# A change to a kernel

A Trainium2 kernel in raw Bass. Each change is traced through the code before it is run; then its result is given, and at the end why.

## The inputs

From the reference program:

~~~python
D_MODEL = 1024
BATCH = 1
SEQ = 256
DEPTH = 2
N_MIXERS = 2
SB_HEADS = 16
SB_HEAD_DIM = D_MODEL // SB_HEADS
Q_BLOCK = 128
RET_HEADS = 8
RET_QK_DIM = D_MODEL // RET_HEADS
RET_V_DIM = 2 * RET_QK_DIM
RET_CHUNK = 128
ROPE_BASE = 10000.0
N_EXPERTS = 16
N_GROUPS = 4
EXPERTS_PER_GROUP = N_EXPERTS // N_GROUPS
TOP_K = 2
D_EXPERT = D_MODEL // 2
N_SB = (DEPTH + 1) // 2
N_RET = DEPTH // 2
DEEPNORM_ALPHA = (2 * DEPTH) ** 0.25
DEEPNORM_BETA = (8 * DEPTH) ** -0.25
LN_EPS = 1e-5
DEPTH_2 = 1
SSM_WIDTH = D_MODEL // 2
SSM_GROUP = 16
SSM_GROUPS = SSM_WIDTH // SSM_GROUP
SSM_STATE = 64
DT_MIN = 1e-3
DT_MAX = 1e-1
ATTN_HEADS = 8
ATTN_KV_HEADS = 2
HEAD_DIM = 64
ATTN_WIDTH = ATTN_HEADS * HEAD_DIM
IDX_HEADS = 8
IDX_DIM = 32
TOPK_MAX = 256
ROPE_THETA = 10000.0
NEG_BIG = -1e30
PEER_HEADS = 8
PEER_KEYS = 128
PEER_EXPERTS = PEER_KEYS * PEER_KEYS
PEER_KEY_DIM = 128
PEER_TOPK = 16
PEER_CHUNK = 128
NORM_EPS = 1e-6
IN_WIDTH = sum(IN_SPLITS)
_drawn_inputs = setup_inputs
def setup_inputs(seed=0):
    out = dict(first_inputs(seed))
    for name, value in second_inputs(seed + 1).items():
        if name != "x":
            out[name + "_2"] = value
    return out
def setup_inputs(seed=0):
    import zlib
    import numpy as np
    out = dict(_drawn_inputs(seed))
    spreads = {}
    factors = {'ret_gn_g': 2.8,
     'a_re_2': 200.0,
     'norm_f_g_2': 22.945,
     'a_im_2': 30.376,
     'log_dt_2': 30.824,
     'b_re_2': 37.92,
     'b_im_2': 37.152,
     'c_re_2': 35.232,
     'c_im_2': 38.168}
    for name, (base, spread) in spreads.items():
        noise = np.random.default_rng([zlib.crc32(name.encode()), seed]).standard_normal(out[name].shape)
        drawn = base * np.exp(spread * noise) if base else spread * noise
        out[name] = __import__('jax').numpy.asarray(drawn.astype(out[name].dtype))
    for name, factor in factors.items():
        out[name] = (out[name] * factor).astype(out[name].dtype)
    return out
~~~

## The kernel

This version passes the check below. Parts that the changes do not touch are left out, as marked.

~~~python
from contextlib import ExitStack
import concourse.bass as bass
import numpy as np
from concourse import mybir
from concourse.alu_op_type import AluOpType as ALU
F32 = mybir.dt.float32
BF16 = mybir.dt.bfloat16
I32 = mybir.dt.int32
F32R = mybir.dt.float32r
U32 = mybir.dt.uint32
ACT = mybir.ActivationFunctionType
AX = mybir.AxisListType
P = 128
T = 256
TT = T // P
D = 1024
KD = D // P
CHUNK = 4096
COLS = CHUNK // KD
# ... lines 20 to 24 left out
SB_HEADS = 16
SB_DIM = D // SB_HEADS
# ... lines 27 to 46 left out
FIRST_MODS = [(0, p) for p in range(MODS)] + [(1, p) for p in range(MODS)] + [(2, p) for p in range(SPLIT_K)]
LATER_MODS = [(2, p) for p in range(SPLIT_K, MODS)] + [(3, p) for p in range(MODS)]
# ... lines 49 to 53 left out
class Core:
# ... lines 55 to 59 left out
        self.bank = ctx.enter_context(nc.psum_tensor("bank", [P, 8, 512], F32))
# ... lines 61 to 75 left out
    def sb(self, name, shape, dt=F32):
        return self.ctx.enter_context(self.nc.sbuf_tensor(name, shape, dt))
    def sem(self, name):
        self.stage_sems.append(self.nc.alloc_semaphore(name))
        return self.stage_sems[-1]
# ... lines 81 to 84 left out
class Chain:
    def __init__(self, eng, sem):
        self.eng, self.sem, self.n = eng, sem, 0
    def step(self, ins):
        self.n += 1
        ins.then_inc(self.sem, 1)
        return ins
    def settle(self):
        self.eng.wait_ge(self.sem, self.n)
# ... lines 94 to 103 left out
    K.fetched = max(K.fetched, upto)
def wait_chunk(pe, K, n):
    pe.wait_ge(K.landed[n % RING], 16 * (n // RING + 1))
def feature_product(pe, K, n, xT, bank0, slot=None, land=None):
# ... lines 108 to 116 left out
def token_product(pe, K, n, xT, banks, cols=COLS, kt=KD, start=True, stop=True):
    wait_chunk(pe, K, n)
    w = K.ring[:, n % RING, 0:kt * cols].rearrange("p (k c) -> p k c", k=kt)
    for tt in range(TT):
        for k in range(kt):
            last = pe.matmul(banks[tt], xT[:, k, tt * P:(tt + 1) * P], w[:, k, :],
                             start=(start and k == 0), stop=(stop and k == kt - 1))
    last.then_inc(K.chunk_used, 1)
class SplitProducts:
    Q = 4
    def __init__(self, K, scope, name, n0, x=None, x_done=False):
        split = lambda n, shape: scope.enter_context(K.nc.sbuf_tensor(f"{name}_{n}", [P] + shape, F32R))
        self.K, self.n0 = K, n0
        self.w_hi, self.w_lo = split("w_hi", [self.Q, KD * P]), split("w_lo", [self.Q, KD * P])
        self.x_done = x_done
        self.x_hi, self.x_lo = x or (split("x_hi", [KD, T]), split("x_lo", [KD, T]))
        self.hi_made, self.lo_made, self.used, self.x_high, self.x_low = (
            K.sem(f"{name}_{s}") for s in ("w_high", "w_low", "w_used", "x_high", "x_low"))
    def quarter(self, n, q, by_columns):
# ... lines 136 to 138 left out
        return w.rearrange("p (q k c) -> p q k c", q=self.Q, k=2)[:, q, :, :]
    def shaped(self, w, q, by_columns):
        return w[:, q, :].rearrange("p (k c) -> p k c", k=KD if by_columns else 2)
    def high_x(self, act):
        act.activation(self.x_hi[:], self.K.hT[:], ACT.Copy).then_inc(self.x_high, 1)
    def low_x(self, dve):
        dve.wait_ge(self.x_high, 1)
        dve.tensor_tensor(self.x_lo[:], self.K.hT[:], self.x_hi[:].bitcast(F32), ALU.subtract).then_inc(self.x_low, 1)
    def high_quarter(self, act, n, q, by_columns):
        if q == 0:
            act.wait_ge(self.K.landed[n % RING], 16 * (n // RING + 1))
        done = self.Q * (n - self.n0) + q
        if done >= self.Q:
            act.wait_ge(self.used, done - self.Q + 1)
        act.activation(self.shaped(self.w_hi, q, by_columns), self.quarter(n, q, by_columns),
                       ACT.Copy).then_inc(self.hi_made, 1)
    def high(self, act, n, by_columns):
        for q in range(self.Q):
            self.high_quarter(act, n, q, by_columns)
    def low(self, pool, n, by_columns):
        for q in range(self.Q):
            pool.wait_ge(self.hi_made, self.Q * (n - self.n0) + q + 1)
            pool.tensor_tensor(self.shaped(self.w_lo, q, by_columns), self.quarter(n, q, by_columns),
                               self.shaped(self.w_hi, q, by_columns).bitcast(F32), ALU.subtract).then_inc(self.lo_made, 1)
    def feature_product(self, pe, n, bank0):
        if not self.x_done:
            pe.wait_ge(self.x_low, 1)
        for q in range(self.Q):
            pe.wait_ge(self.lo_made, self.Q * (n - self.n0) + q + 1)
            out = self.K.bank[:, bank0 + q // 2, (q % 2) * T:(q % 2 + 1) * T]
            high, low = (self.shaped(w, q, True) for w in (self.w_hi, self.w_lo))
            for k in range(KD):
                pe.matmul(out, high[:, k, :], self.x_hi[:, k, :], start=(k == 0), stop=False)
                pe.matmul(out, high[:, k, :], self.x_lo[:, k, :], start=False, stop=False)
                last = pe.matmul(out, low[:, k, :], self.x_hi[:, k, :], start=False, stop=(k == KD - 1))
            last.then_inc(self.used, 1)
        pe.wait_ge(self.used, self.Q * (n - self.n0 + 1))
        pe.sem_inc(self.K.chunk_used, 1)
    def token_quarter(self, pe, n, q, banks, x=None, part=0, start=True, stop=True):
        x_hi, x_lo = x or (self.x_hi, self.x_lo)
        pe.wait_ge(self.lo_made, self.Q * (n - self.n0) + q + 1)
        high, low = (self.shaped(w, q, False) for w in (self.w_hi, self.w_lo))
        for tt in range(TT):
            for k2 in range(2):
                k, mine = 2 * q + k2, slice(tt * P, (tt + 1) * P)
                pe.matmul(banks[tt], x_hi[:, part + k, mine], high[:, k2, :], start=(start and k == 0), stop=False)
# ... lines 185 to 190 stand in the diff
    def token_product(self, pe, n, banks):
        for q in range(self.Q):
            self.token_quarter(pe, n, q, banks)
        self.retire(pe, n)
def first_buffers(K, scope):
    sb = lambda n, shape, dt=F32: scope.enter_context(K.nc.sbuf_tensor(n, shape, dt))
    K.hT = sb("hT", [P, KD, T])
    K.mod = sb("mod", [P, 3 * D])
    K.ring = sb("ring", [P, RING, CHUNK])
    K.c_row = sb("c_row", [P, D])
    K.mods, K.mod_bias = sb("mods", [P, 4, MODS]), sb("mod_bias", [P, 4, MODS])
    K.ln_cols, K.cols = sb("ln_cols", [P, 2, 4, KD]), sb("cols", [P, 2, KD])
    K.router, K.router_b = sb("router", [P, KD, EXPERTS]), sb("router_b", [P, EXPERTS])
def split_buffers(K, scope):
    K.x_hi, K.x_lo = (scope.enter_context(K.nc.sbuf_tensor(f"x_{n}", [P, KD, T], F32R)) for n in ("hi", "lo"))
class Modulations:
    def __init__(self, K, scope, name, blocks, slots):
        self.K, self.blocks, self.slots = K, blocks, slots
        self.ring = scope.enter_context(K.nc.sbuf_tensor(f"{name}_mod_ring", [P, slots, D], F32))
        self.junk = K.mod[:, D:2 * D].bitcast(BF16).rearrange("p (b k) -> p b k", b=2)
        self.landed = [K.sem(f"{name}_mod_in{i}") for i in range(slots)]
        self.used = K.sem(f"{name}_mod_used")
    def fetch(self, sp, first, last):
        for b in range(first, last):
            if b >= self.slots:
                sp.wait_ge(self.used, b - self.slots + 1)
            row, p = self.blocks[b]
            sp.dma_start(self.ring[:, b % self.slots, :], self.K.A["ada_t"][row, p]).then_inc(self.landed[b % self.slots], 16)
    def fold(self, dve, first, last):
        c_wide = self.K.bank[:, 6:8, :].rearrange("p b c -> p (b c)")
        for b in range(first, last):
            row, p = self.blocks[b]
            dve.wait_ge(self.landed[b % self.slots], 16 * (b // self.slots + 1))
            if b >= 2:
                dve.wait_ge(self.used, b - 1)
            dve.tensor_tensor_reduce(out=self.junk[:, b % 2, :], in0=self.ring[:, b % self.slots, :], in1=c_wide, scale=1.0, scalar=0.0,
                                     op0=ALU.mult, op1=ALU.add, accum_out=self.K.mods[:, row, p:p + 1]).then_inc(self.used, 1)
def norm_columns(dve, c, K, norm, row):
    c.do(dve.tensor_tensor(K.mods[:, row, 0:SPLIT_K], K.mods[:, row, 0:SPLIT_K], K.mod_bias[:, row, 0:SPLIT_K], ALU.add))
    shift, scale = (K.mods[:, row, i:SPLIT_K:2] for i in range(2))
    c.step(dve.tensor_tensor(K.cols[:, 0, :], K.ln_cols[:, 0, norm, :], scale, ALU.mult))
    c.do(dve.tensor_tensor(K.cols[:, 1, :], K.ln_cols[:, 1, norm, :], scale, ALU.mult))
    c.do(dve.tensor_tensor(K.cols[:, 1, :], K.cols[:, 1, :], shift, ALU.add))
class GateRow:
    def __init__(self, K, name, row, banks):
        self.K, self.row, self.banks = K, row, banks
        self.column, self.diagonal, self.made, self.taken = (
            K.sem(f"{name}_gate_{s}") for s in ("column", "diagonal", "made", "taken"))
        self.diag = K.mod[:, 0:D].rearrange("p (k f) -> p k f", k=KD)
    def vector(self, dve):
        gate = self.K.mods[:, self.row, SPLIT_K:MODS]
        dve.tensor_tensor(gate, gate, self.K.mod_bias[:, self.row, SPLIT_K:MODS], ALU.add).then_inc(self.column, 1)
    def scalar_diagonal(self, act):
        act.wait_ge(self.column, 1)
        for k in range(KD):
            gate = self.K.mods[:, self.row, SPLIT_K + k:SPLIT_K + k + 1]
            act.activation(self.diag[:, k, :], self.K.ident, ACT.Copy, scale=gate).then_inc(self.diagonal, 1)
    def tensor(self, pe):
        pe.wait_ge(self.diagonal, KD)
        for i in range(2):
            pe.matmul(self.K.bank[:, self.banks + i, :], self.K.ones_neg, self.diag[:, 4 * i:4 * i + 4, :], start=True,
                      stop=True).then_inc(self.made, 1)
    def scalar_take(self, act):
        for i in range(2):
            act.wait_ge(self.made, i + 1)
            act.activation(self.K.mod[:, 2 * D + i * 512:2 * D + (i + 1) * 512], self.K.bank[:, self.banks + i, :], ACT.Copy,
                           scale=-1.0).then_inc(self.taken, 1)
def turn_tokens(pe, K, h, h_ready, turned):
# ... lines 259 to 263 left out
    last.then_inc(turned, 1)
def evacuate_turned(act, K, turned, evac):
    act.wait_ge(turned, 1)
    for b in range(4):
        act.activation(K.hT[:, 2 * b:2 * b + 2, :], K.bank[:, (6 + b) % 8, :].rearrange("p (k t) -> p k t", k=2),
                       ACT.Copy).then_inc(evac, 1)
def router_logits(pe, K, norm, tt):
    pe.wait_ge(norm.h_first, tt + 1)
    pe.wait_ge(norm.h_second, tt + 1)
    for k in range(KD):
        pe.matmul(K.bank[:, 0, tt * EXPERTS:(tt + 1) * EXPERTS], K.hT[:, k, tt * P:(tt + 1) * P], K.router[:, k, :],
                  start=(k == 0), stop=(k == KD - 1))
class LayerNorm:
    def __init__(self, K, scope, name, s, split=False, last=False, by_half=False):
        self.K, self.s, self.split, self.last, self.by_half = K, s, split, last, by_half
# ... lines 279 to 281 left out
        self.y_made, self.chain, self.var_ready, self.std_ready, self.x_ready, self.turned = (
            K.sem(f"{name}_norm_{n}") for n in ("y_made", "dve", "var", "std", "x_ready", "turned"))
        self.h_first, self.h_second, self.x_high = (K.sem(f"{name}_norm_{n}") for n in ("h_first", "h_second", "x_high"))
    def tensor_turn(self, pe, tt):
        for half in range(2):
# ... lines 287 to 290 left out
            last.then_inc(self.turned, 1)
    def scalar_std(self, act, tt):
        act.wait_ge(self.var_ready, tt + 1)
        act.activation(self.std[:, tt:tt + 1], self.mv[:, tt, 1:2], ACT.Sqrt, bias=self.eps[:]).then_inc(self.std_ready, 1)
    def scalar_take(self, act, tt):
        K, mine = self.K, slice(tt * P, (tt + 1) * P)
        act.wait_ge(self.turned, 2 * tt + 1)
        for k in range(4):
            last = act.activation(K.hT[:, k, mine], K.bank[:, 4 + 2 * tt, k * P:(k + 1) * P], ACT.Identity,
                                  bias=K.cols[:, 1, k:k + 1], scale=K.cols[:, 0, k:k + 1])
        last.then_inc(self.h_first, 1)
        if self.split:
            for half, ready in ((0, self.h_first), (1, self.h_second)):
                act.wait_ge(ready, tt + 1)
                ks = slice(4 * half, 4 * half + 4)
                act.activation(K.x_hi[:, ks, mine], K.hT[:, ks, mine], ACT.Copy).then_inc(self.x_high, 1)
    def start(self, dve):
        self.c = Chain(dve, self.chain)
        self.c.step(dve.memset(self.eps[:], LN_EPS))
    def vector_half(self, dve, n, tt, half):
        K, c, s, cols = self.K, self.c, self.s, slice(half * 512, (half + 1) * 512)
        dve.wait_ge(self.y_made, n + 1)
        c.do(dve.tensor_tensor(s[:, tt, cols], K.bank[:, 2 * (1 - half) + tt if self.by_half else 2 * tt + half, :], K.mod[:, 2 * D + half * 512:2 * D + (half + 1) * 512],
                               ALU.mult))
        c.do(dve.scalar_tensor_tensor(s[:, tt, cols], K.x[:, tt, cols], ALPHA, s[:, tt, cols], ALU.mult, ALU.add))
        c.do(dve.bn_stats(self.stats[:, tt, half, :], s[:, tt, cols]))
    def vector_var(self, dve, tt):
        dve.bn_aggr(self.mv[:, tt, :], self.stats[:, tt, :, :]).then_inc(self.var_ready, 1)
    def vector_norm(self, dve, tt):
        K, c, s = self.K, self.c, self.s
        dve.wait_ge(self.std_ready, tt + 1)
        c.do(dve.reciprocal(self.std[:, tt:tt + 1], self.std[:, tt:tt + 1]))
        for half in range(2):
            cols = slice(half * 512, (half + 1) * 512)
            dve.tensor_scalar(K.x[:, tt, cols], s[:, tt, cols], self.mv[:, tt, 0:1], self.std[:, tt:tt + 1], ALU.subtract,
                              ALU.mult).then_inc(self.x_ready, 1)
    def vector_take(self, dve, tt):
        K, c, mine = self.K, self.c, slice(tt * P, (tt + 1) * P)
        dve.wait_ge(self.turned, 2 * tt + 2)
        for k in range(4, KD):
            last = dve.tensor_scalar(K.hT[:, k, mine], K.bank[:, 5 + 2 * tt, (k - 4) * P:(k - 3) * P], K.cols[:, 0, k:k + 1],
                                     K.cols[:, 1, k:k + 1], ALU.mult, ALU.add)
        last.then_inc(self.h_second, 1)
        if self.split:
            for half in range(2):
                dve.wait_ge(self.x_high, 2 * tt + half + 1)
                ks = slice(4 * half, 4 * half + 4)
                c.step(dve.tensor_tensor(K.x_lo[:, ks, mine], K.hT[:, ks, mine], K.x_hi[:, ks, mine].bitcast(F32), ALU.subtract))
def affine_rows(sp, K, norm, g_row, b_row, rows_in):
    sp.dma_start(g_row, K.A["ln_g"][norm:norm + 1, :].to_broadcast([P, D])).then_inc(rows_in, 16)
    sp.dma_start(b_row, K.A["ln_b"][norm:norm + 1, :].to_broadcast([P, D])).then_inc(rows_in, 16)
def stick_breaking_stage(K):
    nc = K.nc
    n0 = START["sb_in"]
    W = T + P
    act_done, dve_done, q_zeroed, zeroed = (K.sem(f"sb_{s}") for s in ("act_done", "dve_done", "q_zeroed", "v_zeroed"))
    with ExitStack() as stage:
        sb = lambda n, s: stage.enter_context(nc.sbuf_tensor(f"sb_{n}", s, F32))
        oT = sb("oT", [P, KD, T])
        mods = Modulations(K, stage, "sb", FIRST_MODS, 6)
        heads = stage.enter_context(ExitStack())
        sb = lambda n, s: heads.enter_context(nc.sbuf_tensor(f"sb_{n}", s, F32))
        qz = sb("qz", [P, SB_HEADS, T])
        kT = sb("kT", [P, KD, T])
        vz = sb("vz", [P, TT, SB_HEADS, P])
# ... lines 356 to 373 stand in the diff
                    fetch_chunks(sp, K, n0 + j + 1 + RING)
                mods.fetch(sp, HEAD_MODS, HEAD_MODS + mods.slots)
            @block.gpsimd
# ... lines 377 to 386 stand in the diff
                pe.wait_ge(K.loaded, 32)
                for k in range(KD):
# ... lines 389 to 397 stand in the diff
                    if j < 4:
                        products.feature_product(pe, n0 + j, b)
                    else:
                        products.token_product(pe, n0 + j, [K.bank[:, b + tt, :] for tt in range(TT)])
            def empty(eng, i, done):
                def scaled(out, src, scale):
                    if i == 0:
                        return eng.activation(out, src, ACT.Copy, scale=scale)
                    return eng.tensor_scalar(out, src, scale, None, ALU.mult)
                eng.wait_ge(q_zeroed, 1)
                for j in range(6):
                    if i == 0 and j < 5:
                        products.high(eng, n0 + j + 1, j + 1 < 4)
                    if j == 4:
                        eng.wait_ge(zeroed, 1)
# ... lines 413 to 418 stand in the diff
                        scaled(kT[:, c:c + 2, :], src.rearrange("p (c t) -> p c t", c=2), 1.0).then_inc(done, 1)
                        continue
                    for half in range(2):
                        lo = half * SB_DIM
# ... lines 423 to 429 stand in the diff
                            last = scaled(vz[:, i, head:head + 7:2, lo:lo + SB_DIM], heads_v[:, :, half, :], 1.0)
                    last.then_inc(done, 1)
            @block.scalar
            def _(act):
                act.dma_start(K.consts[:], K.A["consts"]).then_inc(K.loaded, 16)
                act.dma_start(K.x[:], K.A["x_tokens"]).then_inc(K.loaded, 16)
                act.dma_start(K.ln_cols[:], K.A["ln_cols"]).then_inc(K.small_loaded, 16)
                act.dma_start(K.router[:], K.A["router_w"]).then_inc(K.small_loaded, 16)
                act.dma_start(K.router_b[:], K.A["router_b"].to_broadcast([P, EXPERTS])).then_inc(K.small_loaded, 16)
# ... lines 439 to 450 stand in the diff
                empty(act, 0, act_done)
            @block.vector
            def _(dve):
                c = Chain(dve, chain)
# ... lines 455 to 469 stand in the diff
                                       "a_masked", "o_made", "o_done"))
        act_chain = K.sem("sb_act")
        with nc.Block() as block:
            NB = 3
            zabs, soft_b, sp_b, a_b = (sb(n, [P, NB, W]) for n in ("zabs", "softb", "spb", "ab"))
            zbank = lambda h: K.bank[:, h % 2, 0:W]
            sbank = lambda h: K.bank[:, 2 + h % 2, 0:W]
            def diagonal(buf):
                return buf.rearrange("p (b q) -> p b q", q=P)[:, 0:3:2, :]
            @block.sync
            def _(sp):
                mods.fetch(sp, HEAD_MODS + mods.slots, REST + mods.slots)
            @block.tensor
            def _(pe):
                def scores(h, out, tile, stop):
                    if tile == 0:
                        return pe.matmul(out[:, 0:T], kT[:, h // 2, 0:P], qz[:, h, :], start=True, stop=stop)
                    return pe.matmul(out[:, T:W], kT[:, h // 2, P:T], qz[:, h, P:T], start=True, stop=stop)
                for i in range(SB_HEADS + 3):
                    if i < SB_HEADS:
                        if i >= 2:
                            pe.wait_ge(sp_made, i - 1)
                        scores(i, zbank(i), 0, True)
                        scores(i, zbank(i), 1, True).then_inc(z_made, 1)
# ... lines 494 to 505 left out
                    if h >= 0:
                        pair, a = h // 2, a_b[:, h % NB, :]
                        out = K.bank[:, 4 + pair % 2, 0:T]
                        if h % 2 == 0 and pair >= 2:
                            pe.wait_ge(o_done, pair - 1)
# ... lines 511 to 517 left out
            def _(dve):
                mods.fold(dve, HEAD_MODS, HEAD_MODS + 2)
                for i in range(SB_HEADS + 4):
                    h = i - 1
                    if 0 <= h < SB_HEADS:
# ... lines 523 to 527 left out
                        mods.fold(dve, HEAD_MODS + 2 + h, HEAD_MODS + 3 + h)
# ... lines 529 to 533 left out
            def _(act):
                act.preload_act_table_set("natural_log_exp_and_others")
                for i in range(SB_HEADS + 1):
                    if i < SB_HEADS:
# ... lines 538 to 544 left out
                        act.activation(soft_b[:, i % NB, :], zabs[:, i % NB, :], ACT.Ln, bias=1.0).then_inc(soft, 1)
# ... lines 546 to 565 left out
        with ExitStack() as scope, nc.Block() as block:
# ... lines 567 to 569 left out
            chain = K.sem("sb_out_dve")
            @block.sync
            def _(sp):
                mods.fetch(sp, REST + mods.slots, len(FIRST_MODS))
                fetch_chunks(sp, K, next_start("sb_out") + RING)
            @block.tensor
            def _(pe):
                def product(tt, dh):
# ... lines 578 to 583 left out
                    if tt == TT - 1:
                        pe.wait_ge(norm.y_made, 2 * tt + dh + 1)
                        pe.sem_inc(K.chunk_used, 1)
# ... lines 587 to 604 left out
            def _(dve):
                c = Chain(dve, chain)
                dve.wait_ge(mods.used, REST)
# ... lines 608 to 625 left out
def moe_stage(K, layer):
    nc = K.nc
    name = f"moe{layer}"
    n0, n_end = START[name], next_start(name)
    s_ = lambda s: K.sem(f"{name}_{s}")
    exp_ready, exp_made, group_ready, ranks_made, weights_ready, flag_ready = (
        s_(s) for s in ("exp_ready", "exp_made", "group", "ranks", "weights", "flag"))
    silu_done, prod_done, hidden_done, chain, spread, copied = (
        s_(s) for s in ("silu", "prod", "hidden", "dve", "spread", "copied"))
    with ExitStack() as stage:
# ... lines 636 to 642 left out
        rows_in, scaled, x_made, h_turned, h_made = (s_(s) for s in ("rows_in", "scaled", "x_made", "h_turned", "h_made"))
# ... lines 644 to 648 left out
        Q = 4
        split = lambda n, shape: stage.enter_context(nc.sbuf_tensor(f"{name}_{n}", [P] + shape, F32R))
        w_hi, w_lo = split("w_hi", [Q, CHUNK // Q]), split("w_lo", [Q, CHUNK // Q])
# ... lines 652 to 666 left out
        def route(dve, c):
# ... lines 668 to 673 left out
            dve.tensor_tensor(pr[:], lg[:], bc(col[:, 0, :], EXPERTS), ALU.subtract).then_inc(exp_ready, 1)
# ... lines 675 to 701 left out
            dve.tensor_tensor(col[:, 4, :], top[:, :, 1], top[:, :, 0], ALU.subtract).then_inc(exp_ready, 1)
# ... lines 703 to 717 left out
        def combine(dve, c):
# ... lines 719 to 724 left out
            dve.sem_inc(weights_ready, 1)
        made, spread_w, hot_ready, wide_ready, gathered, slots_h, slots_l = (
            s_(s) for s in ("made", "spread_w", "hot_ready", "wide", "gathered", "slots_h", "slots_l"))
        hi_done, lo_done, q_used, turned, hid_h, hid_l, taken = (
# ... lines 729 to 737 left out
        def tensor_gathered(pe):
            pe.sem_inc(q_used, Q)
            pe.wait_ge(hot_ready, TT)
            pe.wait_ge(h_made, 4)
            pe.wait_ge(gate.taken, 2)
            def gather(i):
                for k in range(KD):
                    for tt in range(TT):
                        if i is None:
                            one = hot[:, tt, 0, :]
                        else:
                            one = hot[:, tt, bass.ds(i + 1, 1), :].rearrange("p o s -> p (o s)")
                        last = pe.matmul(K.bank[:, 2 + k // 4, k % 4 * P:(k % 4 + 1) * P], h[:, tt, k * P:(k + 1) * P],
                                         one, start=(tt == 0), stop=(tt == 1))
# ... lines 752 to 764 left out
            def quarters(c, product):
                for q in range(Q):
                    pe.wait_ge(lo_done, Q * c[1] + (Q * c[0] + q + 1))
                    product(q, w_hi[:, q, :], w_lo[:, q, :]).then_inc(q_used, 1)
            def up_product(i, r, m):
                def product(q, high, low):
                    for k in (2 * q, 2 * q + 1):
                        x_high, x_low = slots_hi[:, k * P:(k + 1) * P], slots_lo[:, k * P:(k + 1) * P]
                        cols = slice(k % 2 * COLS, (k % 2 + 1) * COLS)
# ... lines 774 to 778 left out
            def turn_hidden(e):
# ... lines 780 to 782 left out
                last.then_inc(turned, 1)
            def down_product(c, e, r):
                def product(q, high, low):
                    x_high, x_low = hid_hi[:, q * P:(q + 1) * P], hid_lo[:, q * P:(q + 1) * P]
# ... lines 787 to 827 left out
        def scalar_gathered(act):
            def high(c, after=None):
                at = n0 + c[0]
                for q in range(Q):
                    if q == 0:
                        act.wait_ge(K.landed[at % RING], 16 * (at // RING + 1) if isinstance(c[1], int) else
                                    16 * (3 * PER_GROUP // RING) * c[2] + 16 * (at // RING + 1))
                    act.wait_ge(q_used, Q * c[1] + (Q * c[0] + q + 1))
                    act.activation(w_hi[:, q, :], K.ring[:, at % RING, q * CHUNK // Q:(q + 1) * CHUNK // Q],
                                   ACT.Copy).then_inc(hi_done, 1)
                    if after and q in after:
                        after[q]()
            def of(i, r, m):
                return chunk(i, r, m) + (i,)
            def slots_high(i):
                act.wait_ge(gathered, 1 if i is None else i + 2)
                act.activation(slots_hi[:], K.bank[:, 2:4, :].rearrange("p b c -> p (b c)"), ACT.Copy).then_inc(slots_h, 1)
            def hidden_high(e):
                act.wait_ge(turned, e)
                act.activation(hid_hi[:], K.bank[:, 4, :], ACT.Copy).then_inc(hid_h, 1)
            def silu_gate(i, r, e):
                c = chunk(i, r, 0)
                act.wait_ge(q_used, Q * c[1] + (Q * c[0] + 2 * Q))
# ... lines 851 to 853 left out
            def take(g, done):
                act.wait_ge(q_used, done)
                out = y_all[:, g, :] if isinstance(g, int) else y_all[:, bass.ds(g, 1), :].rearrange("p o d -> p (o d)")
                act.activation(out, K.bank[:, 6:8, :].rearrange("p b c -> p (b c)"), ACT.Copy).then_inc(taken, 1)
            slots_high(None)
            act.wait_ge(made, 1)
            act.activation(hotT[:].rearrange("p g t -> p (g t)"), K.bank[:, 4:6, :].rearrange("p b c -> p (b c)"), ACT.Copy).then_inc(copied, 1)
# ... lines 861 to 883 left out
        def vector_gathered(dve, c_):
# ... lines 885 to 888 left out
            def low(c, after=None):
                at = n0 + c[0]
                for q in range(Q):
                    dve.wait_ge(hi_done, Q * c[1] + (Q * c[0] + q + 1))
                    dve.tensor_tensor(w_lo[:, q, :], K.ring[:, at % RING, q * CHUNK // Q:(q + 1) * CHUNK // Q],
                                      w_hi[:, q, :].bitcast(F32), ALU.subtract).then_inc(lo_done, 1)
                    if after and q in after:
                        after[q]()
                dve.wait_ge(lo_done, Q * c[1] + (Q * c[0] + Q))
                dve.sem_inc(K.chunk_used, 1)
            def slots_low(i):
                dve.wait_ge(slots_h, 1 if i is None else i + 2)
                dve.tensor_tensor(slots_lo[:], K.bank[:, 2:4, :].rearrange("p b c -> p (b c)"), slots_hi[:].bitcast(F32),
                                  ALU.subtract).then_inc(slots_l, 1)
            def hidden_low(e):
                dve.wait_ge(hid_h, e)
                dve.tensor_tensor(hid_lo[:], K.bank[:, 4, :], hid_hi[:].bitcast(F32), ALU.subtract).then_inc(hid_l, 1)
            def make_hidden(i, r, e, c=None):
                c = c or chunk(i, r, 1)
                dve.wait_ge(q_used, Q * c[1] + (Q * c[0] + 2 * Q))
                dve.wait_ge(silu_done, e + 1)
                if i is not None or r:
                    dve.wait_ge(turned, e)
# ... lines 912 to 939 left out
        def tensor_dense(pe):
# ... lines 941 to 983 left out
            pe.sem_inc(norm.y_made, 2 * TT)
            if not norm.last:
                norm.tensor_turn(pe, 0)
        def scalar_dense(act):
# ... lines 988 to 993 left out
            for n in range(EXPERTS // 2):
                act.wait_ge(spread, n + 1)
                act.activation(w_all[:, 2 * n:2 * n + 2, :], K.bank[:, n % 4, :].rearrange("p (e t) -> p e t", e=2),
                               ACT.Copy, scale=-1.0).then_inc(copied, 1)
# ... lines 998 to 1028 left out
        with nc.Block() as block:
# ... lines 1030 to 1045 left out
            def _(pool):
# ... lines 1047 to 1049 left out
                for tt, cols in pieces:
                    pool.tensor_tensor(K.x[:, tt, cols], K.x[:, tt, cols], g_row[:, cols], ALU.mult).then_inc(scaled, 1)
                for n, (tt, cols) in enumerate(pieces):
                    pool.wait_ge(scaled, n + 1)
                    pool.tensor_tensor(K.x[:, tt, cols], K.x[:, tt, cols], b_row[:, cols], ALU.add).then_inc(x_made, 1)
            @block.tensor
            def _(pe):
# ... lines 1057 to 1068 left out
                pe.wait_ge(h_made, 4)
# ... lines 1070 to 1079 left out
            def _(act):
                def first_high(quarters):
                    for q in quarters:
                        act.activation(w_hi[:, q, :], K.ring[:, n0 % RING, q * CHUNK // Q:(q + 1) * CHUNK // Q],
                                       ACT.Copy).then_inc(hi_done, 1)
                act.wait_ge(K.landed[n0 % RING], 16 * (n0 // RING + 1))
                first_high((0, 1))
                def take_h(n):
                    act.wait_ge(h_turned, n + 1)
                    act.activation(h[:, n // 2, n % 2 * 512:(n % 2 + 1) * 512], K.bank[:, 4 + n, :], ACT.Copy).then_inc(h_made, 1)
# ... lines 1090 to 1146 left out
def retention_stage(K):
    nc = K.nc
    n0 = START["ret_in"]
    CH, FROM = 16, 5
    s_ = lambda s: K.sem(f"ret_{s}")
    small_in, pos_in, turns_ready, trig_ready, chain = (s_(s) for s in ("small_in", "pos_in", "turns", "trig", "dve"))
    act_done, dve_done, swapped, rotated, wide = (s_(s) for s in ("act_done", "dve_done", "swapped", "rotated", "c_wide"))
    s_made, decayed, o_made, o_copied, gn_in, centred = (
        s_(s) for s in ("s_made", "decayed", "o_made", "o_copied", "gn_in", "centred"))
    var_ready, std_ready, out_ready, turned, x_high, x_low, rows_in = (
        s_(s) for s in ("var", "std", "out", "turned", "x_high", "x_low", "rows_in"))
    with ExitStack() as stage:
# ... lines 1159 to 1163 left out
        x_hi = sb("x_hi", [P, 2 * KD, T], F32R)
        with ExitStack() as early:
            decay = sb("decay", [P, RET_HEADS, 2 * P], scope=early)
        x_lo = sb("x_lo", [P, 2 * KD, T], F32R)
        opened = sb("opened", [P, 2, TT, COLS])
        products = SplitProducts(K, stage, "ret_all", n0, (K.x_hi, K.x_lo), True)
        mods = Modulations(K, stage, "ret", LATER_MODS, 3)
# ... lines 1171 to 1190 left out
        with nc.Block() as block:
            @block.sync
            def _(sp):
                sp.dma_start(pos, K.A["positions"].to_broadcast([P, T])).then_inc(pos_in, 16)
                sp.dma_start(freq[:], K.A["inv_freq"]).then_inc(pos_in, 16)
                sp.dma_start(decay[:], K.A["decay"]).then_inc(small_in, 16)
# ... lines 1197 to 1209 left out
            def _(pe):
                def swap(n):
                    pe.wait_ge(act_done if n % 2 == 0 else dve_done, n // 2 + 1)
# ... lines 1213 to 1222 left out
                def values(h):
# ... lines 1224 to 1227 left out
                    pe.wait_ge(dve_done, 5 + h // 2)
# ... lines 1229 to 1232 left out
                def turn_pair(p):
                    for h in (2 * p, 2 * p + 1):
                        pe.wait_ge(out_ready, h + 1)
                        if p:
                            pe.wait_ge(x_low, h - 1)
# ... lines 1238 to 1243 left out
                        last.then_inc(turned, 1)
                for j in range(4):
                    if j == 3:
                        pe.wait_ge(act_done, 1)
                        pe.wait_ge(dve_done, 1)
# ... lines 1249 to 1252 left out
                for j in range(4, 12):
                    evacuated = 2 if j == 4 else j - 1
                    pe.wait_ge(act_done, evacuated)
                    pe.wait_ge(dve_done, min(evacuated, 8))
# ... lines 1257 to 1270 left out
                for j in range(12, CH):
# ... lines 1272 to 1274 left out
                    for q in range(products.Q):
                        if q % 2 == 0:
                            pe.wait_ge(x_low, 4 * part + q + 2)
# ... lines 1278 to 1284 left out
                    if part:
                        pe.sem_inc(norm.y_made, TT)
# ... lines 1287 to 1291 left out
            def _(act):
                def copy_values(h):
                    act.wait_ge(o_made, h + 1)
                    act.activation(o[:, :, h, :], K.bank[:, 5, :].rearrange("p (t e) -> p t e", t=TT),
                                   ACT.Copy).then_inc(o_copied, 1)
                def deviations(group):
                    act.wait_ge(var_ready, group + 1)
                    hs = slice(4 * group, 4 * group + 4)
                    act.activation(std[:, hs, :], mv[:, hs, :, 1], ACT.Sqrt, bias=eps[:]).then_inc(std_ready, 1)
                def high_pair(p):
                    for h in (2 * p, 2 * p + 1):
                        act.wait_ge(turned, h + 1)
                        act.activation(x_hi[:, 2 * h:2 * h + 2, :], K.bank[:, 4 + h % 2, :].rearrange("p (k t) -> p k t", k=2),
                                       ACT.Copy).then_inc(x_high, 1)
# ... lines 1306 to 1308 left out
                for j in range(CH):
                    if j == FROM:
                        act.wait_ge(rotated, 8)
                        act.activation(K.bank[:, 6:8, :].rearrange("p b c -> p (b c)"), K.c_row[:], ACT.Copy).then_inc(wide, 1)
# ... lines 1313 to 1459 left out
def rms_norm_turn_stage(K, name, gain, before=None, load=None, room=None, out=None):
    nc = K.nc
    row_in, chain, ss_ready, std_ready, h_ready, turned, evac = (
# ... lines 1463 to 1510 left out
class Second:
    def __init__(self, K, scope, scan):
        self.K = K
# ... lines 1514 to 1525 left out
        self.c_in, self.c_parts = sb("s5_c_in", [P, 2, NT, 16]), sb("s5_c_parts", [P, 4, NT, 16])
# ... lines 1527 to 1535 left out
    def more_tables(self, scope):
        self.last_tables = scope.enter_context(self.K.nc.sbuf_tensor("s5_tables_b", [P, S5_TILES * T], F32))
# ... lines 1538 to 1551 left out
def second_mixer_stage(K, S, queries):
# ... lines 1553 to 1557 left out
    unit_made, unit_taken, short_made, swapped, rotated, zeroed, chain = (
# ... lines 1559 to 1582 left out
    bias = S.last_tables[:, 1792:2304].rearrange("p (t s) -> p t s", t=TT)
# ... lines 1584 to 1591 left out
    pair = lambda n: [S.qT[:, 0:2, :], S.qT[:, 2:4, :], kT, S.qiT[:]][n]
    halves = lambda a: a.rearrange("p (c t) -> p c t", c=2)
    own = lambda tt: slice(tt * P, (tt + 1) * P)
    with nc.Block() as block:
# ... lines 1596 to 1636 left out
        def _(pe):
# ... lines 1638 to 1648 left out
            def short(tt):
                n, cols = n_in + 3, 136
# ... lines 1651 to 1859 left out
        def _(act):
# ... lines 1861 to 1863 left out
            def tables(b):
# ... lines 1865 to 1868 left out
                act.activation(tab(first, last, 0), tab(first, last, 0), ACT.Sin, scale=-TWO_PI,
                               bias=S.quarter[:]).then_inc(tab_done, 1)
# ... lines 1871 to 1989 left out
            def deviation(tt):
                act.wait_ge(half_ready, tt + 1)
                act.wait_ge(squared, 2 * tt + 2)
                act.activation(S.ss[:, 2 * tt + 1:2 * tt + 2], S.ss[:, 2 * tt + 1:2 * tt + 2], ACT.Sqrt, scale=1.0 / D,
                               bias=S.ss[:, 2 * tt:2 * tt + 1]).then_inc(std_made, 1)
# ... lines 1995 to 2009 left out
        def _(dve):
# ... lines 2011 to 2115 left out
            def pick_round(tt, r):
# ... lines 2117 to 2119 left out
                src = work[:, 0:w] if r else score[:, tt, 0:w]
# ... lines 2121 to 2179 left out
            def open_ssm(g):
                tt, cols = g // 2, slice(g % 2 * 512, (g % 2 + 1) * 512)
# ... lines 2182 to 2205 left out
            for n in range(4):
                tt, cols = n // 2, slice(n % 2 * 512, (n % 2 + 1) * 512)
# ... lines 2208 to 2213 left out
            def add_out(n):
                tt, cols = n // 2, slice(n % 2 * 512, (n % 2 + 1) * 512)
# ... lines 2216 to 2224 left out
            def normed(tt):
# ... lines 2226 to 2228 left out
                for half in range(2):
                    cols = slice(half * 512, (half + 1) * 512)
# ... lines 2231 to 2261 left out
def peer_query_stage(K, S, products, scores):
    nc = K.nc
    n_wq, n_keys = START["peer_wq"], START["peer_keys"]
    act_done, dve_done, s_made = (K.sem(f"peerq_{s}") for s in ("act_done", "dve_done", "s_made"))
# ... lines 2266 to 2315 left out
def peer_stage(K, scores, scores_scope, h_hi, h_lo, h_scope):
# ... lines 2317 to 2320 left out
    gelu_done, chain, exp_ready, exp_done = (s_(s) for s in ("gelu", "dve", "exp_ready", "exp_done"))
    with ExitStack() as stage:
# ... lines 2323 to 2337 left out
        QT = 4
# ... lines 2339 to 2341 left out
        u_hi, u_lo = (route.enter_context(nc.sbuf_tensor(f"peer_{n}", [P, HALVES, KD // 2, PK], F32R)) for n in ("u_hi", "u_lo"))
        hi_made, lo_made, halves_used = (s_(s) for s in ("u_hi", "u_lo", "halves_used"))
        turned, selT_done, a_ready, b_ready, g_made, g_used, taken, ones_made = (
# ... lines 2345 to 2356 left out
        with nc.Block() as block:
# ... lines 2358 to 2407 left out
            def _(pool):
                def low(n, i, land):
                    pool.wait_ge(u_in[i], land)
                    for half in range(2):
                        pool.wait_ge(hi_made, 2 * n + (half + 1))
                        b = (2 * i + half) % HALVES
                        pool.tensor_tensor(u_lo[:, b, :, :], u[:, i, KD // 2 * half:KD // 2 * (half + 1), :],
                                           u_hi[:, b, :, :].bitcast(F32), ALU.subtract).then_inc(lo_made, 1)
# ... lines 2416 to 2421 left out
            def _(act):
# ... lines 2423 to 2427 left out
                def high(n, i, land, gated):
                    act.wait_ge(u_in[i], land)
                    for half in range(2):
                        act.wait_ge(halves_used, 2 * n + (half + 1))
                        b = (2 * i + half) % HALVES
                        act.activation(u_hi[:, b, :, :], u[:, i, KD // 2 * half:KD // 2 * (half + 1), :],
                                       ACT.Copy).then_inc(hi_made, 1)
                    if not (isinstance(n, int) and n == 0):
                        gelu(n - 1, (i - 1) % U_SLOTS, gated)
# ... lines 2437 to 2450 left out
            def _(dve):
# ... lines 2452 to 2495 left out
                def one_hots(m, b, used):
# ... lines 2497 to 2501 left out
                    for q in range(QT):
                        one = slice(QT * m + q, QT * m + q + 1) if isinstance(m, int) else bass.ds(QT * m + q, 1)
# ... lines 2504 to 2537 left out
        hi_ready, lo_ready, used = (s_(s) for s in ("hi", "lo", "used"))
        split = lambda n, shape: stage.enter_context(nc.sbuf_tensor(f"peer_{n}", [P, BUFS] + shape, F32R))
        v_hi, v_lo, h_hi, h_lo = split("v_hi", [D]), split("v_lo", [D]), split("h_hi", [T]), split("h_lo", [T])
        with nc.Block() as block:
# ... lines 2542 to 2581 left out
            def _(act):
                def high(n, i, land):
                    act.wait_ge(v_in[i], land)
                    act.wait_ge(used, n + 1)
                    act.activation(h_hi[:, i % BUFS, :], h_tile(n), ACT.Copy)
                    act.activation(v_hi[:, i % BUFS, :], v[:, i, :], ACT.Copy).then_inc(hi_ready, 1)
                tiles(act, high)
            @block.vector
            def _(dve):
                def low(n, i, land):
                    dve.wait_ge(v_in[i], land)
                    dve.wait_ge(hi_ready, n + 1)
                    b = i % BUFS
                    dve.tensor_tensor(h_lo[:, b, :], h_tile(n), h_hi[:, b, :].bitcast(F32), ALU.subtract)
                    dve.tensor_tensor(v_lo[:, b, :], v[:, i, :], v_hi[:, b, :].bitcast(F32), ALU.subtract).then_inc(lo_ready, 1)
# ... lines 2597 to 2599 left out
        K = Core(nc, ctx, inputs)
# ... lines 2601 to 2626 left out
def _chunks(w):
    rows, cols = w.shape
# ... lines 2629 to 2631 left out
def _short(w):
    rows, cols = w.shape
# ... lines 2634 to 2664 left out
    before = np.exp((n + 1.0 + P - 1.0 - m) * lg)
    return np.concatenate([own, before], 2).astype(np.float32)
def layout(a):
# ... lines 2668 to 2671 left out
    pair = np.concatenate([np.concatenate([np.arange(64 * j, 64 * j + 64), np.arange(64 * (j + 4), 64 * (j + 4) + 64)])
# ... lines 2673 to 2739 left out
~~~

## The check

Each version is built for the chip and then run in the instruction-level simulator with its race detector on. The run must end, and the outputs must be finite and agree with the reference within bounds. A version can fail by a data race, a semaphore race, a deadlock, NaN or inf, wrong values, a read of memory that it has not written, or a refusal by the build. The simulator fills memory that was never written with NaN and refuses most reads of bytes that still belong to an earlier tile.

## Change 1, to the kernel above

~~~diff
--- before.py
+++ after.py
@@ -185,6 +185,17 @@
                 pe.matmul(banks[tt], x_hi[:, part + k, mine], low[:, k2, :], start=False, stop=False)
                 last = pe.matmul(banks[tt], x_lo[:, part + k, mine], high[:, k2, :], start=False, stop=(stop and k == KD - 1))
         last.then_inc(self.used, 1)
+    def feature_step(self, pe, n, k, banks):
+        if k == 0:
+            pe.wait_ge(self.lo_made, self.Q * (n - self.n0 + 1))
+        for q in range(self.Q):
+            out = self.K.bank[:, banks[q], 0:T]
+            high, low = (self.shaped(w, q, True)[:, k, :] for w in (self.w_hi, self.w_lo))
+            pe.matmul(out, high, self.x_hi[:, k, :], start=(k == 0), stop=False)
+            pe.matmul(out, high, self.x_lo[:, k, :], start=False, stop=False)
+            last = pe.matmul(out, low, self.x_hi[:, k, :], start=False, stop=(k == KD - 1))
+            if k == KD - 1:
+                last.then_inc(self.used, 1)
     def retire(self, pe, n):
         pe.wait_ge(self.used, self.Q * (n - self.n0 + 1))
         pe.sem_inc(self.K.chunk_used, 1)
@@ -356,18 +367,18 @@
         STEP, FIRST = 3, SPLIT_K
         HEAD_MODS = FIRST + 6 * STEP
         REST = HEAD_MODS + 2 + SB_HEADS
+        FIRST_BANKS = (0, 1, 4, 5)
         with ExitStack() as scope, nc.Block() as block:
             products = SplitProducts(K, scope, "sb_in", n0, (K.x_hi, K.x_lo), True)
-            c_in, small_in, c_wide, turned, cols_ready, h_made, x_high, x_low, chain = (
-                K.sem(f"ada_{s}") for s in ("c_in", "small_in", "c_wide", "turned", "cols", "h", "x_high", "x_low", "dve"))
+            c_in, small_in, c_wide, turned, cols_ready, h_raw, h_made, x_high, x_low, bias_ready, chain = (
+                K.sem(f"ada_{s}") for s in ("c_in", "small_in", "c_wide", "turned", "cols", "h_raw", "h", "x_high", "x_low",
+                                            "bias", "dve"))
             @block.sync
             def _(sp):
                 sp.dma_start(K.c_row[:], K.A["c_row"].to_broadcast([P, D])).then_inc(c_in, 16)
                 sp.dma_start(K.mod_bias[:], K.A["ada_b"]).then_inc(small_in, 16)
-                mods.fetch(sp, 0, 10)
                 fetch_chunks(sp, K, n0 + 1)
-                mods.fetch(sp, 10, FIRST)
-                sp.wait_ge(mods.used, FIRST - 2)
+                mods.fetch(sp, 0, FIRST)
                 fetch_chunks(sp, K, n0 + RING)
                 for j in range(6):
                     mods.fetch(sp, FIRST + STEP * j, FIRST + STEP * (j + 1))
@@ -377,10 +388,11 @@
             def _(pool):
                 pool.memset(qz[:], 0.0).then_inc(q_zeroed, 1)
                 pool.memset(vz[:], 0.0).then_inc(zeroed, 1)
-                for k in range(KD - 2):
+                products.low(pool, n0, True)
+                for k in range(KD):
                     pool.wait_ge(x_high, k + 1)
                     pool.tensor_tensor(K.x_lo[:, k, :], K.hT[:, k, :], K.x_hi[:, k, :].bitcast(F32), ALU.subtract).then_inc(x_low, 1)
-                for j in range(6):
+                for j in range(1, 6):
                     products.low(pool, n0 + j, j < 4)
             @block.tensor
             def _(pe):
@@ -389,9 +401,15 @@
                     for tt in range(TT):
                         out = K.bank[:, k // 2, (k % 2) * T + tt * P:(k % 2) * T + (tt + 1) * P]
                         pe.transpose(out, K.x[:, tt, k * P:(k + 1) * P], K.ident).then_inc(turned, 1)
-                pe.wait_ge(x_low, KD)
-                for j in range(6):
+                pe.wait_ge(h_raw, 4)
+                for k in range(KD):
+                    pe.wait_ge(x_low, k + 1)
+                    products.feature_step(pe, n0, k, FIRST_BANKS)
+                products.retire(pe, n0)
+                for j in range(1, 6):
                     b = 2 * j % 6
+                    if j == 2:
+                        pe.wait_ge(dve_done, 1)
                     if j >= 3:
                         pe.wait_ge(act_done, j - 2)
                         pe.wait_ge(dve_done, j - 2)
@@ -413,6 +431,8 @@
                     if i == 1:
                         mods.fold(eng, FIRST + STEP * j, FIRST + STEP * (j + 1))
                     src = K.bank[:, 2 * j % 6 + i, :]
+                    pair = K.bank[:, FIRST_BANKS[2 * i]:FIRST_BANKS[2 * i] + 2, 0:T] if j == 0 else src.rearrange(
+                        "p (c t) -> p c t", c=2)
                     eng.wait_ge(K.chunk_used, n0 + j + 1)
                     if 2 <= j < 4:
                         c = 4 * (j - 2) + 2 * i
@@ -423,7 +443,7 @@
                         if j < 2:
                             head = 8 * j + 4 * i + half
                             last = scaled(qz[lo:lo + SB_DIM, head:head + 3:2, :],
-                                          src[lo:lo + SB_DIM, :].rearrange("p (c t) -> p c t", c=2), SB_DIM ** -0.5)
+                                          pair[lo:lo + SB_DIM, :, :], SB_DIM ** -0.5)
                         else:
                             head = 8 * (j - 4) + half
                             heads_v = src.rearrange("p (h two d) -> p h two d", two=2, d=SB_DIM)
@@ -439,12 +459,20 @@
                 act.wait_ge(c_in, 16)
                 act.activation(K.bank[:, 6:8, :].rearrange("p b c -> p (b c)"), K.c_row[:], ACT.Silu).then_inc(c_wide, 1)
                 act.activation(K.c_row[:], K.c_row[:], ACT.Silu)
+                for b in range(4):
+                    act.wait_ge(turned, 4 * (b + 1))
+                    act.activation(K.hT[:, 2 * b:2 * b + 2, :], K.bank[:, b, :].rearrange("p (k t) -> p k t", k=2),
+                                   ACT.Copy).then_inc(h_raw, 1)
+                products.high(act, n0, True)
+                act.wait_ge(bias_ready, 1)
                 for k in range(KD):
-                    if k == KD - 2:
-                        products.high(act, n0, True)
-                    act.wait_ge(turned, 4 * (k // 2 + 1))
-                    act.wait_ge(cols_ready, k + 1)
-                    act.activation(K.hT[:, k, :], K.bank[:, k // 2, (k % 2) * T:(k % 2 + 1) * T], ACT.Identity,
+                    act.wait_ge(mods.used, 2 * k + 2)
+                    for i in range(2):
+                        one = K.mods[:, 0, 2 * k + i:2 * k + i + 1]
+                        act.activation(one, one, ACT.Identity, bias=K.mod_bias[:, 0, 2 * k + i:2 * k + i + 1]).then_inc(cols_ready, 1)
+                    act.wait_ge(cols_ready, 2 * k + 2)
+                    act.wait_ge(h_raw, 4)
+                    act.activation(K.hT[:, k, :], K.hT[:, k, :], ACT.Identity,
                                    bias=K.mods[:, 0, 2 * k:2 * k + 1], scale=K.mods[:, 0, 2 * k + 1:2 * k + 2]).then_inc(h_made, 1)
                     act.wait_ge(h_made, k + 1)
                     act.activation(K.x_hi[:, k, :], K.hT[:, k, :], ACT.Copy).then_inc(x_high, 1)
@@ -455,15 +483,9 @@
                 dve.wait_ge(small_in, 16)
                 c.step(dve.tensor_scalar(K.mod_bias[:, :, 1:SPLIT_K:2], K.mod_bias[:, :, 1:SPLIT_K:2], 1.0, None, ALU.add))
                 c.do(dve.tensor_scalar(K.mod_bias[:, :, SPLIT_K:MODS], K.mod_bias[:, :, SPLIT_K:MODS], 1.0, None, ALU.add))
+                dve.sem_inc(bias_ready, 1)
                 dve.wait_ge(c_wide, 1)
-                for k in range(KD):
-                    mods.fold(dve, 2 * k, 2 * k + 2)
-                    dve.wait_ge(mods.used, 2 * k + 2)
-                    pair = K.mods[:, 0, 2 * k:2 * k + 2]
-                    dve.tensor_tensor(pair, pair, K.mod_bias[:, 0, 2 * k:2 * k + 2], ALU.add).then_inc(cols_ready, 1)
-                for k in range(KD - 2, KD):
-                    dve.wait_ge(x_high, k + 1)
-                    dve.tensor_tensor(K.x_lo[:, k, :], K.hT[:, k, :], K.x_hi[:, k, :].bitcast(F32), ALU.subtract).then_inc(x_low, 1)
+                mods.fold(dve, 0, FIRST)
                 empty(dve, 1, dve_done)
         z_made, z_abs, soft, sp_made, sp_masked, s_made, a_made, a_masked, o_made, o_done = (
             K.sem(f"sb_{s}") for s in ("z_made", "z_abs", "soft", "sp_made", "sp_masked", "s_made", "a_made",
~~~

### Trace

1. Hunks in order.
   - `feature_step` is new: one k of all four quarters, into `banks[q]`, columns 0:T, with `used` incremented only at k=7.
   - `FIRST_BANKS = (0, 1, 4, 5)` and the semaphores `h_raw` and `bias_ready` are new.
   - Sync fetches chunk n0, then mods 0..FIRST, without the separate `sp.wait_ge(mods.used, FIRST - 2)`.
   - Pool runs `low(n0)` before all eight `x_lo` slices, then `low` for j=1..5.
   - PE waits `h_raw` 4, runs eight steps, `retire`, j=1..5, with a new `dve_done` wait at j=2.
   - `empty` reads `pair` from `FIRST_BANKS` at j=0.
   - ACT copies banks 0..3 raw to `hT`, splits chunk n0, adds the biases to `K.mods`, and scales `hT` in place.
   - DVE loses the pair adds and the two `x_lo` slices, and gains `sem_inc(bias_ready, 1)` and `mods.fold(dve, 0, FIRST)`.

2. Does interleaving four groups destroy a partial sum? At k=0 each q issues `start=(k == 0)` into bank 0, 1, 4 or 5. The Trainium skill's PSUM page says a first matmul clears the written bits of its whole bank in the quadrants written. Each group has its own bank, so q=1's start leaves bank 0 alone. At k=3 all twelve matmuls carry start False and accumulate. At k=7 the `low` matmul stops each group and increments `used` to 1, 2, 3, 4. Output is T=256 fp32 columns, within one bank. The sum is sound.

3. Do the operands match the old ones? `self.shaped(w, q, True)[:, k, :]` is [P, 128] of F32R, as `high[:, k, :]` was, and `x_hi[:, k, :]` is [P, 256]. The three products are the same.

4. Could PE overwrite transposes not yet read? The transposes put k in bank k//2, four per bank. ACT copy b waits `turned` 4(b+1): 4, 8, 12, 16. So bank b is finished while PE may be in bank b+1, and there is no shared bank. PE then does `pe.wait_ge(h_raw, 4)`, and the increments sit on the copies, so banks 0..3 are free before the first product. Banks 4 and 5 have no earlier user in this block. Banks 6 and 7 hold c_wide, which PE never touches.

5. Banks at the later trips.
   - j=1: b=2, banks 2 and 3, freed by `h_raw`, while ACT reads 0,1 and DVE reads 4,5.
   - j=2: b=4, banks 4 and 5. DVE (i=1) drains `FIRST_BANKS[2]` = 4..5 at j=0, and `pe.wait_ge(dve_done, 1)` covers it.
   - j=3: b=0, banks 0 and 1, with `act_done` 1.
   - j=4: b=2 waits for 2 on both.
   - j=5: b=4 waits for 3.
   
   Each writer waits for the reader of its two banks.

6. Does `pair` carry the right features? For i=0, banks 0:2, columns 0:T, give q=0,1; for i=1, banks 4:6 give q=2,3. The old src of bank b+i split with c=2 gave q=2i+c. Slicing `pair[lo:lo+SB_DIM, :, :]` is [64, 2, 256], equal to `qz[..., head:head+3:2, :]`. At j=1 `pair` is the old rearrangement of src, and in later trips it is unused.

7. Split weights of chunk n0. `high(n0)` waits `landed`, and done=0..3 needs no `used`. Pool `low` waits `hi_made` 1..4. PE at k=0 waits `lo_made` 4. For chunk n0+1, ACT quarter q has done=4+q and waits `used` q+1. That increment is on quarter q's last matmul at k=7, after all eight reads of `w_hi[:, q]` and `w_lo[:, q]`; the TensorE page says MATMULs complete in program order. Pool follows through `hi_made` 5+q. `retire` waits `used` 4 before `chunk_used`. Ring slot reads by ACT and Pool are finished too, since `lo_made` 4 was waited.

8. Who writes `x_lo` now? Pool writes all eight, each after `x_high` k+1, so `x_low` has one incrementing engine and reaches 8. PE waits `x_low` k+1 before step k, which also implies `x_hi[:, k]`. The j=1 product needs all eight, and PE passed k=7 first. Pool reads `hT[:, k]` after its final value, since ACT's `x_hi` copy comes after `h_made` k+1.

9. The modulation adds on ACT. Fold b writes `mods[:, 0, b]` and increments `used`. ACT waits `mods.used` 2k+2: 2 for k=0, 8 for k=3, 16 for k=7. It then adds `mod_bias` in place to columns 2k and 2k+1. DVE only writes later columns meanwhile. `cols_ready` reaches 2k+2 before those columns serve as bias and scale pointers, so the same-engine read after write is closed. Both are [P,1] fp32 SBUF, legal for ACTIVATE.

10. Is `mod_bias` ready? The odd columns get +1 by DVE through `c.step`, then `c.do`. The body of `do` is left out, but the code uses it where the next instruction reads the result, as in `norm_columns`, so it settles both increments. Then `dve.sem_inc(bias_ready, 1)` fires after a completion wait, not just dispatch. DVE waited `small_in` 16 first, so even columns have landed as well. The +1 is added once, giving scale+1 as before.

11. `hT` in place. Raw copies raise `h_raw`; `act.wait_ge(h_raw, 4)` precedes the first scaling. Reading and writing identical elements in one ACTIVATE is elementwise. Pool and PE do not read raw `hT`. An fp32 Copy followed by Identity yields the same affine value.

12. Deadlock hunt.
   - Sync sends c_row, mod_bias, chunk n0, then mods with slots=6: block 6 waits `used` 1, block 15 waits 10.
   - DVE folds need c_wide, ACT's first compute, which needs c_in only.
   - ACT's `high(n0)` needs chunk n0, issued before any mod wait.
   - Pool's `low(n0)` needs `hi_made`, issued by ACT before `x_high`, matching Pool's order.
   - PE step 7 needs `x_low` 8. ACT's `high(n0+1)` needs `used`, from PE, and chunk n0+1, which sync sends after block 15.
   - At j=0 DVE folds 16..18. Sync block 16 waits `used` 11, already reachable, then chunk n0+RING awaits `chunk_used`, from `retire`.
   - PE at j=2 waits `dve_done` 1, needing `q_zeroed`, those folds and `chunk_used`.
   
   No cycle appears.

13. The dropped `sp.wait_ge(mods.used, FIRST - 2)` guarded no printed buffer: `K.ring` and the mod ring are separate tensors, and the slots fetched up to n0+RING are in first use. It only shaped DMA traffic. Mod slots remain guarded by `used`. Junk reuse keeps its `b >= 2` wait. The change adds two semaphores and no SBUF.

14. Weighing up: no fault is followed to an end. The riskiest new access is PE's reuse of banks 4 and 5 at j=2 while DVE may still drain chunk n0, closed by `pe.wait_ge(dve_done, 1)`. Next is the in-place update of `K.mods`, closed by `mods.used` and `cols_ready`. The omitted `Chain.do` and the semaphore budget leave a small residue. A pass is forecast.

Verdict before the run: it passes the check (chance of passing: 91 in 100).

### Result

The version passed the check. It also gave the right result on a Trainium2 chip.

## Why change 1 passed

A near version failed with a semaphore race:

~~~text
SemaphoreRace: DVE (I-961) increments semaphore 131:ada_x_low from 6 to 7 and is not ordered after PE (I-228)'s wait for it >= 1, which can be met by Pool (I-156) (incremented it to 1) and also by this update: on hardware the wait may pass after either.
~~~

From that version to this one:

~~~diff
--- before.py
+++ after.py
@@ -390,5 +390,5 @@
                 pool.memset(vz[:], 0.0).then_inc(zeroed, 1)
                 products.low(pool, n0, True)
-                for k in range(KD - 2):
+                for k in range(KD):
                     pool.wait_ge(x_high, k + 1)
                     pool.tensor_tensor(K.x_lo[:, k, :], K.hT[:, k, :], K.x_hi[:, k, :].bitcast(F32), ALU.subtract).then_inc(x_low, 1)
@@ -487,7 +487,4 @@
                 dve.wait_ge(c_wide, 1)
                 mods.fold(dve, 0, FIRST)
-                for k in range(KD - 2, KD):
-                    dve.wait_ge(x_high, k + 1)
-                    dve.tensor_tensor(K.x_lo[:, k, :], K.hT[:, k, :], K.x_hi[:, k, :].bitcast(F32), ALU.subtract).then_inc(x_low, 1)
                 empty(dve, 1, dve_done)
         z_made, z_abs, soft, sp_made, sp_masked, s_made, a_made, a_masked, o_made, o_done = (
~~~

The easiest place to break is the semaphore `x_low`. PE now waits in steps, `pe.wait_ge(x_low, k + 1)` for k = 0 to 7, instead of once with `pe.wait_ge(x_low, KD)`.

A stepped wait means "slice k is made" only if the increments come in slice order. Pool's `for k in range(KD):` gives that: one engine makes all eight `x_lo` slices in order, and each slice carries its own increment.

The near version kept `range(KD - 2)` on Pool and left slices 6 and 7 to DVE. DVE waits for `x_high`, which orders it after ACT but neither after PE's waits nor after the Pool increments that they count. The message names exactly this: DVE's increment from 6 to 7 is not ordered after PE's wait for >= 1, which Pool's increment to 1 or DVE's could meet. The rule for such a `>=` wait is that an increment which the wait did not count, but by which it can also be met, must be ordered after that wait or after the increments that it counted.

In the passing kernel before the change the same split between Pool and DVE was safe. PE's only printed wait there was for KD = 8, which needs all six Pool and both DVE increments. The near version's chip behaviour was not run; this version gave the right result on the chip.

The trace in hindsight. Step 8 decided it: "`x_low` has one incrementing engine and reaches 8", which is what the near version lacked. Step 14 ranked the reuse of banks 4 and 5 as riskiest; `pe.wait_ge(dve_done, 1)` does close that, though the near run failed at `x_low`.

Step 7 miscounts: "all eight reads of `w_hi[:, q]`". Each k uses `high` in two matmuls, so 16 matmuls read that quarter of `w_hi` and 8 read `w_lo`. Its ordering argument stands, because `used` rises on the last of them.

Step 10 rests on the left-out `Chain.do`, and steps 12 and 13 on left-out `fetch_chunks` and constants. The pass settles the doubts in step 14 about `Chain.do` and the semaphore budget for this build.

To carry over. When one wait for a full total is split into stepped waits, list every engine that increments that semaphore: two unordered incrementers can be safe under the full total and race under the steps.
